# A change to a kernel

A Trainium2 kernel in raw Bass. Each change is traced through the code before it is run; then its result is given, and at the end why.

## The inputs

From the reference program:

~~~python
D_MODEL = 2048
BATCH = 1
SEQ = 256
DEPTH = 2
GRID_W = 64
CTX_LEN = 256
N_MIXERS = 2
N_SSD = (DEPTH + 1) // 2
N_MLA = DEPTH // 2
SSD_EXPAND = 2
D_INNER = SSD_EXPAND * D_MODEL
SSD_HEAD_DIM = 64
SSD_HEADS = D_INNER // SSD_HEAD_DIM
SSD_GROUPS = 8
SSD_STATE = 128
SSD_CONV = 5
SSD_CHUNK = 128
SSD_GN = SSD_GROUPS * SSD_STATE
CONV_CH = D_INNER + 2 * SSD_GN
SSD_IN = 2 * D_INNER + 2 * SSD_GN + 2 * SSD_HEADS
DT_MIN = 1e-3
DT_MAX = 1e-1
MLA_HEADS = 16
Q_RANK = 512
KV_RANK = 512
QK_NOPE = 128
QK_ROPE = 64
V_DIM = 128
MLA_GATE = MLA_HEADS * V_DIM
MLA_IN = Q_RANK + KV_RANK + QK_ROPE + MLA_GATE
ATTN_BLOCK = 128
ROPE_BASE = 10000.0
ALPHA = (2 * DEPTH) ** 0.25
BETA = (8 * DEPTH) ** -0.25
LN_EPS = 1e-5
RMS_EPS = 1e-6
kernel_name = 'hybrid_ssd_mla_deepnorm_prefix'
_drawn_inputs = setup_inputs
def setup_inputs(seed: int = 0) -> dict:
    key = jax.random.key(seed)
    ks = iter(jax.random.split(key, 40))
    def nrm(shape, scale):
        return jax.random.normal(next(ks), shape, jnp.float32) * scale
    def unif(shape, lo, hi):
        return jax.random.uniform(next(ks), shape, jnp.float32, lo, hi)
    dt0 = jnp.exp(unif((N_SSD, 2, SSD_HEADS), math.log(DT_MIN), math.log(DT_MAX)))
    return {
        'x': nrm((BATCH, SEQ, D_MODEL), 1.0),
        'c': nrm((BATCH, D_MODEL), 1.0),
        'ctx': nrm((BATCH, CTX_LEN, D_MODEL), 1.0),
        'c_ctx': nrm((D_MODEL,), 1.0),
        'ada_w': nrm((DEPTH, D_MODEL, 3 * D_MODEL), D_MODEL ** -0.5),
        'ada_b': nrm((DEPTH, 3 * D_MODEL), 0.02),
        'ln_g': 1.0 + nrm((DEPTH, D_MODEL), 0.05),
        'ln_b': nrm((DEPTH, D_MODEL), 0.02),
        'ssd_w_in': nrm((N_SSD, D_MODEL, SSD_IN), D_MODEL ** -0.5),
        'ssd_conv_w': nrm((N_SSD, SSD_CONV, CONV_CH), SSD_CONV ** -0.5),
        'ssd_conv_b': nrm((N_SSD, CONV_CH), 0.02),
        'ssd_dt_bias': dt0 + jnp.log(-jnp.expm1(-dt0)),
        'ssd_a_log': jnp.log(unif((N_SSD, 2, SSD_HEADS), 1.0, 16.0)),
        'ssd_d': 1.0 + nrm((N_SSD, SSD_HEADS), 0.1),
        'ssd_norm_w': 1.0 + nrm((N_SSD, D_INNER), 0.05),
        'ssd_w_out': nrm((N_SSD, D_INNER, D_MODEL), BETA * D_INNER ** -0.5),
        'mla_w_in': nrm((N_MLA, D_MODEL, MLA_IN), D_MODEL ** -0.5),
        'mla_q_norm': 1.0 + nrm((N_MLA, Q_RANK), 0.05),
        'mla_kv_norm': 1.0 + nrm((N_MLA, KV_RANK), 0.05),
        'mla_w_uq': nrm((N_MLA, Q_RANK, MLA_HEADS * (QK_NOPE + QK_ROPE)), Q_RANK ** -0.5),
        'mla_w_ukv': nrm((N_MLA, KV_RANK, MLA_HEADS * (QK_NOPE + V_DIM)), KV_RANK ** -0.5),
        'mla_w_o': nrm((N_MLA, MLA_GATE, D_MODEL), BETA * MLA_GATE ** -0.5),
    }
def setup_inputs(seed=0):
    import zlib
    import numpy as np
    out = dict(_drawn_inputs(seed))
    spreads = {}
    factors = {'ctx': 3.468,
     'ada_b': 5.238,
     'ssd_conv_b': 8.0,
     'ssd_d': 8.0,
     'ssd_norm_w': 5.28,
     'mla_q_norm': 8.0,
     'mla_kv_norm': 8.0}
    for name, (base, spread) in spreads.items():
        noise = np.random.default_rng([zlib.crc32(name.encode()), seed]).standard_normal(out[name].shape)
        drawn = base * np.exp(spread * noise) if base else spread * noise
        out[name] = __import__('jax').numpy.asarray(drawn.astype(out[name].dtype))
    for name, factor in factors.items():
        out[name] = (out[name] * factor).astype(out[name].dtype)
    return out
~~~

## The kernel

This version passes the check below. Parts that the changes do not touch are left out, as marked.

~~~python
from contextlib import ExitStack
import numpy as np
import concourse.bass as bass
from concourse import mybir
F32 = mybir.dt.float32
F32R = mybir.dt.float32r
ALU = mybir.AluOpType
ACT = mybir.ActivationFunctionType
AX = mybir.AxisListType
P = 128
D = 2048
KT = D // P
T = 512
TC = 256
NC = T // P
GROUPS = 8
GT = 4
HG = 8
HD = 64
TAPS = 5
RING = 4
# ... lines 22 to 30 left out
WOUT_AT = DT_UNITS + GROUPS * PROJ_UNITS
WOUT_UNITS = 16
EARLY = WOUT_UNITS - 2
EARLY_FROM = 4
MLA_AT = WOUT_AT + 4 * WOUT_UNITS
GATE_UNITS = 32
LATENT_UNITS = 18
HEAD_AT = MLA_AT + GATE_UNITS + LATENT_UNITS
HEAD_UNITS = 7
WO_AT = HEAD_AT + 4 * HEAD_UNITS
WO_UNITS = 8
# ... lines 42 to 48 stand in the diff
ADA_K = D // GROUPS
ADA_UNITS = 16
ADA_DOTS = 8
CONV_AT = 0
NORM_AT = CONV_AT + GROUPS * 36
# ... lines 54 to 61 left out
DT_ROW, WST_ROW, ECS_ROW, ETOT_ROW, A_ROW, D_ROW = 0, 8, 16, 24, 32, 40
TAB_ROWS = 41
LINKS_PER_GROUP = 60
STEPS = [(0, 0), (0, 1), (0, 2), (0, 3), (1, 1), (1, 0), (1, 3), (1, 2)]
DIAG = [0, 1, 3, 2]
# ... lines 67 to 72 stand in the diff
        self.eng, self.sem, self.base, self.n = eng, sem, 0, 0
    def link(self, ins):
        self.n += 1
        ins.then_inc(self.sem, 1)
        self.eng.wait_ge(self.sem, self.base + self.n)
    def enter(self, i, start, per):
        self.base, self.n = i * per + start, 0
    def leave(self, turns, start, per):
        assert self.n == per, f"{self.n} links in a turn"
        self.base, self.n = start + turns * per, 0
def program(nc, hbm):
    with ExitStack() as ctx:
        def sem(name):
            return ctx.enter_context(nc.semaphore(name))
        place = [-(-nc.sbuf_base // 32) * 32]
        def sb(name, shape, dtype=F32):
            t = nc.alloc_sbuf_tensor_at(name, [P] + shape, dtype, offset=place[0])
            place[0] += int(np.prod(shape)) * 4
            place[0] = -(-place[0] // 32) * 32
            assert place[0] <= nc.sbuf_usable_end, (name, place[0])
            return t
# ... lines 94 to 97 left out
        ident = sb("ident", [P])
# ... lines 99 to 101 left out
        cond = sb("cond", [KT, 2])
        mod0 = sb("mod0", [32, 2])
        modl = sb("modl", [64, 2])
        us = sb("us", [KT, 2])
        ub = sb("ub", [KT, 2])
        stat = sb("stat", [64])
        region_u = place[0]
# ... lines 109 to 115 stand in the diff
        place[0] = region_l
        ada = sb("ada", [2, 4, ADA_K])
        condg = sb("condg", [2, ADA_K])
        part = sb("part", [ADAL, 2])
        sz = sb("sz", [NC, T])
        region_y = place[0]
        pad = sb("pad", [2, 2, TC + TAPS - 1])
        xbc = sb("xbc", [6, T])
        after_xbc = place[0]
# ... lines 125 to 141 left out
        place[0] = region_u
        y_all = sb("y_all", [2 * KT, T])
        place[0] = region_l
        r_c = sb("r_c", [2, D])
        place[0] = region_y
# ... lines 147 to 149 left out
        r_x = sb("r_x", [2, D])
# ... lines 151 to 153 left out
        place[0] = region_rows
        rows0 = sb("rows0", [2, D])
        utmp1 = sb("utmp1", [2, T])
        bn = sb("bn", [NC, 24])
        place[0] = region_l
# ... lines 159 to 162 left out
        kr = sb("kr", [T])
        assert place[0] <= region_y + 16384
        place[0] = region_rows
# ... lines 166 to 173 left out
        place[0] = region_u
        og_hi = sb("og_hi", [HEADS, TC], F32R)
        og_lo = sb("og_lo", [HEADS, TC], F32R)
        region_h = place[0]
        qn = sb("qn", [4, TC])
        qr = sb("qr", [2, TC])
        qrt = sb("qrt", [2, TC])
        kn = sb("kn", [4, T])
        v = sb("v", [NC, T])
        prob = sb("prob", [2, T])
# ... lines 184 to 189 stand in the diff
        tri_loaded = sem("tri_loaded")
        raw_loaded = [sem(f"raw_loaded{q}") for q in range(RING)]
        ada0_loaded = [sem(f"ada0_loaded{q}") for q in range(ADA0_RING)]
        ada_loaded = [sem(f"ada_loaded{q}") for q in range(2)]
        hi_ready, lo_ready, w_used = sem("hi_ready"), sem("lo_ready"), sem("w_used")
        ada0_pe, ada0_dve, ada_used = sem("ada0_pe"), sem("ada0_dve"), sem("ada_used")
# ... lines 196 to 199 left out
        utmp_ready, uhi_ready, u_ready = sem("utmp_ready"), sem("uhi_ready"), sem("u_ready")
# ... lines 201 to 221 left out
        yhi_ready, ylo_ready, wo_full, wo_taken = (
            sem("yhi_ready"), sem("ylo_ready"), sem("wo_full"), sem("wo_taken"))
        rows0_loaded, lnvar_ready, lnroot_ready, ln_ready = (
            sem("rows0_loaded"), sem("lnvar_ready"), sem("lnroot_ready"), sem("ln_ready"))
        rt_full, rt_taken = sem("rt_full"), sem("rt_taken")
        x1_ready, trig_loaded = sem("x1_ready"), sem("trig_loaded")
        g1_full, g1_taken = sem("g1_full"), sem("g1_taken")
# ... lines 229 to 235 left out
        hq_full, hq_act, hq_dve = sem("hq_full"), sem("hq_act"), sem("hq_dve")
        qrot_full, qr_ready = sem("qrot_full"), sem("qr_ready")
        s_full, max_ready, p_ready, p_scaled = (
            sem("s_full"), sem("max_ready"), sem("p_ready"), sem("p_scaled"))
# ... lines 240 to 242 left out
        out_taken, rows1_loaded, fvar_ready, froot_ready, out_ready, stored = (
            sem("out_taken"), sem("rows1_loaded"), sem("fvar_ready"), sem("froot_ready"),
            sem("out_ready"), sem("stored"))
        dve_step, act_step = sem("dve_step"), sem("act_step")
        block = ctx.enter_context(nc.Block())
        @block.sync
        def _(sp):
# ... lines 250 to 254 left out
            sp.dma_start(cond_rows[:], hbm["cond_rows"].to_broadcast([P, 2, D])).then_inc(cond_loaded, 16)
            for t in range(ADA0):
                if t >= ADA0_RING:
                    if t - ADA0_RING in ADA0_ON_PE:
                        sp.wait_ge(ada0_pe, ADA0_ON_PE.index(t - ADA0_RING) + 1)
                    else:
                        sp.wait_ge(ada0_dve, ADA0_ON_DVE.index(t - ADA0_RING) + 1)
                sp.dma_start(ada0[:, t % ADA0_RING], hbm["ada0"][t].rearrange("p (k n) -> p k n", k=KT)).then_inc(
# ... lines 263 to 271 left out
            sp.wait_ge(u_ready, KT)
            sp.dma_start(y[:, 0, 0:128], hbm["dt_bias"].to_broadcast([P, 128])).then_inc(rows_loaded, 16)
            sp.dma_start(y[:, 1, 0:128], hbm["a_log"].to_broadcast([P, 128])).then_inc(rows_loaded, 16)
            sp.dma_start(tab[:, D_ROW, :], hbm["d_skip"].to_broadcast([P, 64])).then_inc(rows_loaded, 16)
# ... lines 276 to 284 left out
            def load_cond(g):
                if not isinstance(g, int) or g > 0:
                    sp.wait_ge(ada_used, g * ADA_UNITS * ADA_DOTS)
                sp.dma_start(condg[:], hbm["cond_groups"][g].to_broadcast([P, 2, ADA_K])).then_inc(condg_loaded, 16)
# ... lines 289 to 318 left out
            for n, rows in enumerate((r_c, r_x)):
                sp.dma_start(rows[:], hbm["x_tm"][2 * n:2 * n + 2].rearrange("c p n -> p c n")).then_inc(
                    res_loaded, 16)
            with sp.Fori(0, (MLA_AT + RING - late) // RING) as i:
                for q in range(RING):
                    load_unit(i * RING + (late + q), (late + q) % RING)
            sp.wait_ge(wo_taken, NC * 4)
            for n in range(2):
                sp.dma_start(rows0[:, n, :], hbm["ln_rows"][0, n].to_broadcast([P, D])).then_inc(rows0_loaded, 16)
            sp.dma_start(trig[:], hbm["trig"]).then_inc(trig_loaded, 16)
            sp.dma_start(rot[:], hbm["consts"][2]).then_inc(rot_loaded, 16)
            with sp.Fori(0, (UNITS - MLA_AT - RING) // RING - 1) as i:
                for q in range(RING):
                    load_unit(i * RING + (MLA_AT + RING + q), (MLA_AT + q) % RING)
            sp.wait_ge(ogl_ready, HEADS)
            for n in range(2):
                sp.dma_start(rows1[:, n, :], hbm["ln_rows"][1, n].to_broadcast([P, D])).then_inc(rows1_loaded, 16)
            for s in range(MLA_AT + RING * ((UNITS - MLA_AT - RING) // RING), UNITS):
                load_unit(s, s % RING)
            for c in range(2):
                sp.wait_ge(out_ready, c + 1)
                sp.dma_start(hbm["out"][0, c * P:c * P + P, :], r_x[:, c]).then_inc(stored, 16)
            sp.wait_ge(stored, 32)
        @block.gpsimd
        def _(pool):
            def low(s, slot):
# ... lines 345 to 352 stand in the diff
                    h, odd = divmod(j, 2)
                    if odd and h < 8:
                        c = DIAG[h // 2]
                        pool.wait_ge(slice_ready, g + 1)
                        pool.wait_ge(seg_full, g * 8 + h)
                        for n, a in enumerate((a_hi, a_lo)):
                            for d in range(2):
                                heads = a[:, 2 * c + d, h % 2 * 4:h % 2 * 4 + 4].bitcast(F32)
                                ins = nc.gpsimd.tensor_tensor(
                                    am[:, n, d], tri[:, d].bitcast(F32).unsqueeze(1).to_broadcast([P, 4, P]),
                                    heads.unsqueeze(2).to_broadcast([P, 4, P]), ALU.mult)
                        ins.then_inc(am_ready, 1)
                    if proj:
                        low(g * PROJ_UNITS + (ahead + j), (ahead + j) % RING)
                    elif 0 <= j - EARLY_FROM < EARLY:
                        s = WOUT_AT + SPLIT_AHEAD + j - EARLY_FROM
                        low(s, s % RING)
            pool.wait_ge(consts_ready, 1)
            group(0, True)
            with pool.Fori(1, GROUPS - 1) as i:
# ... lines 373 to 382 stand in the diff
            step = Step(act, act_step)
            def split_high(s, slot, turn=None, first=False):
                act.wait_ge(raw_loaded[slot], 16 * turn)
                if not first:
# ... lines 387 to 398 left out
            for s in range(SPLIT_AHEAD):
                split_at(0, s, None)
            for k in range(KT):
                act.wait_ge(utmp_ready, k + 1)
                nc.scalar.activation(u_hi[:, k], utmp0[:, k % 2], ACT.Copy).then_inc(uhi_ready, 1)
            split_at(0, SPLIT_AHEAD, None)
            split_at(1, SPLIT_AHEAD, None)
            act.wait_ge(rows_loaded, 48)
            nc.scalar.activation(y[:, 2, 0:128], y[:, 1, 0:128], ACT.Exp).then_inc(arow_exp, 1)
            act.wait_ge(dt_abs, 1)
            nc.scalar.activation(xw[:], y[:, 3], ACT.Exp, scale=-1.0).then_inc(dt_exp, 1)
# ... lines 410 to 426 left out
            for j in range(PROJ_UNITS):
# ... lines 428 to 430 left out
                if j == 5:
                    act.wait_ge(cs_diff, 1)
                    nc.scalar.activation(tab[:, ECS_ROW:ECS_ROW + 8].rearrange("p r h -> p (r h)"), ps[:, 5], ACT.Exp).then_inc(cs_exp, 1)
                    nc.scalar.activation(tab[:, ETOT_ROW:ETOT_ROW + 8].rearrange("p r h -> p (r h)"), ps[:, 6], ACT.Exp).then_inc(cs_exp, 1)
                    nc.scalar.activation(xw[:], xw[:], ACT.Exp).then_inc(cs_exp, 1)
# ... lines 436 to 440 left out
            def group(g, proj):
                for j in range(PROJ_UNITS):
# ... lines 443 to 474 left out
                    if j % 2 == 0 and 2 <= j < 18:
# ... lines 476 to 478 left out
                        nc.scalar.activation(em[:, h % 2].rearrange("p a n -> p (a n)"), ps[:, 4 + h % 2],
                                             ACT.Exp).then_inc(decay_ready, 1)
                    if j in (13, 15, 17, 19):
# ... lines 482 to 484 left out
                        nc.scalar.activation(sz[:, c], y[:, c], ACT.Square,
                                             accum_out=stat[:, c:c + 1]).then_inc(sq_done, 1)
                act.wait_ge(var_ready, g + 1)
                nc.scalar.activation(stat[:, 8:12], stat[:, 4:8], ACT.Sqrt).then_inc(root_ready, 1)
# ... lines 489 to 516 left out
            act.wait_ge(lnvar_ready, 1)
            nc.scalar.activation(stat[:, 20:24], stat[:, 16:20], ACT.Sqrt).then_inc(lnroot_ready, 1)
            for k in range(KT):
                act.wait_ge(utmp_ready, KT + k + 1)
                nc.scalar.activation(u_hi[:, k], utmp1[:, k % 2], ACT.Copy).then_inc(uhi_ready, 1)
            with act.Fori(0, 4) as i:
                for t in range(4):
# ... lines 524 to 526 left out
                    act.wait_ge(w_used, i * 8 + (MLA_AT + 2 * t + 2))
# ... lines 528 to 530 left out
            for j in range(LATENT_UNITS):
                s = lat + j + SPLIT_AHEAD
                split_high(s, s % RING, turn=s // RING + 1)
                if j % 2 == 1:
# ... lines 535 to 538 left out
                    if t < 4:
                        src, dst = ps[:, 4 + t, 0:TC], cq[:, t]
                    elif t < 8:
                        src, dst = ps[:, t - 4], ckv[:, t - 4]
                    else:
                        src, dst = ps[:, 4], kr[:]
                    nc.scalar.activation(dst, src, ACT.Copy).then_inc(lat_taken, 1)
                    if t < 8:
# ... lines 547 to 549 left out
                        nc.scalar.activation(sq[:, t % 2, 0:n], src, ACT.Square).then_inc(sq_ready, 1)
# ... lines 551 to 554 left out
            for t in range(8):
                act.wait_ge(cn_ready, t + 1)
                src, dst = (cq[:, t], cq_hi[:, t]) if t < 4 else (ckv[:, t - 4], ckv_hi[:, t - 4])
                nc.scalar.activation(dst, src, ACT.Copy).then_inc(chi_ready, 1)
            for b in range(4):
                for j in range(HEAD_UNITS):
                    s = HEAD_AT + b * HEAD_UNITS + j + SPLIT_AHEAD
                    split_high(s, s % RING, turn=s // RING + 1)
                    if j < 2:
                        act.wait_ge(w_used, s - SPLIT_AHEAD + 1)
                        act.wait_ge(s_full, 8 * b)
                        nc.scalar.activation(qn[:, 2 * j:2 * j + 2].rearrange("p a n -> p (a n)"), ps[:, j], ACT.Copy).then_inc(hq_act, 1)
                    if j in (3, 4):
                        act.wait_ge(w_used, s - SPLIT_AHEAD + 1)
                        for n in range(2):
                            nc.scalar.activation(kn[:, 2 * (j - 3) + n], ps[:, 3 + 2 * (j - 3) + n], ACT.Copy).then_inc(hq_act, 1)
                act.wait_ge(w_used, HEAD_AT + HEAD_UNITS * (b + 1))
                act.wait_ge(o_full, 4 * b)
                for n in range(2):
                    nc.scalar.activation(v[:, n], ps[:, n], ACT.Copy).then_inc(hq_act, 1)
                def exp_scores(n):
                    m = 8 * b + n
# ... lines 577 to 583 stand in the diff
                    nc.scalar.activation(og_hi[:, 4 * b + hh], sq[:, hh % 2, 0:TC], ACT.Copy).then_inc(ogh_ready, 1)
                for n in range(8):
                    exp_scores(n)
                    if n % 2 == 1 and n >= 3:
                        gated_high(n // 2 - 1)
                gated_high(3)
            with act.Fori(0, 3) as i:
                for u in range(WO_UNITS):
                    s = WO_AT + u + SPLIT_AHEAD
                    split_high(i * WO_UNITS + s, s % RING, turn=i * (WO_UNITS // RING) + (s // RING + 1))
            for s in range(WO_AT + 3 * WO_UNITS + SPLIT_AHEAD, UNITS):
                split_high(s, s % RING, turn=s // RING + 1)
            act.wait_ge(fvar_ready, 1)
            nc.scalar.activation(stat[:, 28:30], stat[:, 24:26], ACT.Sqrt).then_inc(froot_ready, 1)
        @block.vector
        def _(dve):
            step = Step(dve, dve_step)
            link = step.link
# ... lines 602 to 605 left out
            link(vec.tensor_copy(tri[:].rearrange("p a b -> p (a b)"), utmp0[:, 0, 0:256]))
            link(vec.tensor_copy(strict[:].rearrange("p a b -> p (a b)"), utmp0[:, 0, 256:512]))
            vec.memset(stat[:], 0.0).then_inc(consts_ready, 1)
            dve.wait_ge(cond_ready, 2)
            flat_w = lambda ap: ap.rearrange("p k n -> p (k n)")
            for t in ADA0_ON_DVE:
                dve.wait_ge(ada0_loaded[t % ADA0_RING], 16 * (t // ADA0_RING + 1))
                for s in range(2):
                    ins = vec.scalar_tensor_tensor(
                        out=flat_w(ps[:, 0:4]), in0=flat_w(ada0[:, t % ADA0_RING]), scalar=1.0,
# ... lines 616 to 618 left out
                ins.then_inc(ada0_dve, 1)
                dve.wait_ge(ada0_dve, ADA0_ON_DVE.index(t) + 1)
# ... lines 621 to 624 left out
            link(vec.tensor_tensor(mod0[:], mod0[:],
                                   par[:, ADA0_AT:ADA0_AT + 32].unsqueeze(2).to_broadcast([P, 32, 2]), ALU.add))
            link(vec.tensor_copy(modl[:], par[:, ADAL_AT:ADAL_AT + ADAL].unsqueeze(2).to_broadcast([P, ADAL, 2])))
            link(vec.tensor_scalar(mod0[:, 16:32], mod0[:, 16:32], 1.0, None, ALU.add))
            def modulate(n, k, dst, src, scale, shift):
                if n >= 2:
                    dve.wait_ge(u_ready, n - 1)
                for s in range(2):
                    ins = vec.tensor_scalar(dst[:, s * TC:s * TC + TC], src[:, s * TC:s * TC + TC],
                                            scale[:, s:s + 1], shift[:, s:s + 1], ALU.mult, ALU.add)
# ... lines 635 to 649 stand in the diff
            chunks = lambda ap: ap.rearrange("p (c h) -> p c h", c=NC)
            dve.wait_ge(w_used, DT_UNITS)
            dve.wait_ge(rows_loaded, 48)
            link(vec.tensor_tensor(chunks(tmp[:]), ps[:, 0:4, 0:128],
                                   y[:, 0, 0:128].unsqueeze(1).to_broadcast([P, NC, 128]), ALU.add))
# ... lines 655 to 680 left out
            def conv_weights(g_next):
                if isinstance(g_next, int):
                    src = par[:, CONV_AT + 36 * g_next:CONV_AT + 36 * g_next + 36]
                else:
                    src = par[:, bass.ds(g_next * 36 + CONV_AT, 36)]
# ... lines 686 to 705 left out
            def y_low(count, u):
                dve.wait_ge(yhi_ready, count)
                u = u % WOUT_UNITS
                vec.tensor_tensor(yr_lo[:, u % 2], y_all[:, 2 * u:2 * u + 2], yr_hi[:, u % 2].bitcast(F32),
                                  ALU.subtract).then_inc(ylo_ready, 1)
            def group(g, proj):
                if isinstance(g, int):
                    src = tab[:, :, g * HG:g * HG + HG]
                    nsrc = par[:, NORM_AT + GT * g:NORM_AT + GT * g + GT]
                else:
                    src = tab[:, :, bass.ds(g * HG, HG)]
# ... lines 717 to 720 left out
                vec.tensor_tensor(a_lo[:], gt[:, A_ROW:A_ROW + 8], a_hi[:].bitcast(F32),
                                  ALU.subtract).then_inc(slice_ready, 1)
# ... lines 723 to 820 left out
                vec.tensor_tensor(modl[:], modl[:], part[:], ALU.add).then_inc(ada_taken, 1)
            group(0, True)
            start = step.base + step.n
            with dve.Fori(1, GROUPS - 1) as i:
                step.enter(i - 1, start, LINKS_PER_GROUP)
                group(i, True)
            step.leave(GROUPS - 2, start, LINKS_PER_GROUP)
# ... lines 828 to 838 left out
            def add_block(block, bank):
                col = bass.ds(block * T, T)
                for c in range(NC):
                    dve.wait_ge(w_used, block * WOUT_UNITS + (WOUT_AT + WOUT_UNITS))
                    link(vec.tensor_tensor(wtmp[:, c % 2], ps[:, bank + c], gate0[:, c // 2, col], ALU.mult))
# ... lines 844 to 873 stand in the diff
            link(vec.tensor_scalar(us[:], modl[:, 32:48], 1.0, None, ALU.add))
            link(vec.tensor_tensor(ub[:], us[:], par[:, LNB_AT:LNB_AT + 16].unsqueeze(2).to_broadcast([P, KT, 2]), ALU.mult))
            link(vec.tensor_tensor(ub[:], ub[:], modl[:, 16:32], ALU.add))
            link(vec.tensor_tensor(us[:], us[:], par[:, LNG_AT:LNG_AT + 16].unsqueeze(2).to_broadcast([P, KT, 2]), ALU.mult))
            dve.wait_ge(ln_ready, 4)
# ... lines 879 to 887 stand in the diff
                ins = vec.tensor_tensor(r_x[:, c], r_x[:, c], rows0[:, 1], ALU.add)
            ins.then_inc(x1_ready, 1)
            for b in range(4):
                dve.wait_ge(g1_full, b + 1)
                vec.tensor_copy(gate1[:, b * T:b * T + T], ps[:, 4 + b]).then_inc(g1_taken, 1)
# ... lines 893 to 897 left out
            for m in range(2):
# ... lines 899 to 901 left out
                for t in range(4):
                    src = (cq, ckv)[m][:, t]
                    w = par[:, (QN_AT, KVN_AT)[m] + t:(QN_AT, KVN_AT)[m] + t + 1]
                    dve.wait_ge(lat_taken, 4 * m + t + 1)
                    vec.scalar_tensor_tensor(out=src, in0=src, scalar=w, in1=rsd[:, m, 0:n], op0=ALU.mult,
                                             op1=ALU.mult).then_inc(cn_ready, 1)
                for t in range(4):
                    hi, lo = ((cq_hi, cq_lo), (ckv_hi, ckv_lo))[m]
                    dve.wait_ge(chi_ready, 4 * m + t + 1)
                    vec.tensor_tensor(lo[:, t], (cq, ckv)[m][:, t], hi[:, t].bitcast(F32),
                                      ALU.subtract).then_inc(clo_ready, 1)
# ... lines 913 to 915 left out
            link(vec.tensor_tensor(kr[:, TC:T], kr[:, TC:T], trig[:, 0], ALU.mult))
            vec.tensor_tensor(kr[:, TC:T], kr[:, TC:T], sq[:, 0, 0:TC], ALU.add).then_inc(kr_ready, 1)
            for b in range(4):
                dve.wait_ge(w_used, HEAD_AT + HEAD_UNITS * b + 3)
                dve.wait_ge(s_full, 8 * b)
                vec.tensor_copy(qr[:].rearrange("p a n -> p (a n)"), ps[:, 2]).then_inc(hq_dve, 1)
# ... lines 922 to 927 left out
                both = lambda ap: ap.unsqueeze(1).to_broadcast([P, 2, TC])
                vec.tensor_tensor(qrt[:], ps[:, 7].rearrange("p (a n) -> p a n", a=2), both(trig[:, 1]), ALU.mult)
                link(vec.tensor_tensor(qr[:], qr[:], both(trig[:, 0]), ALU.mult))
                vec.tensor_tensor(qr[:], qr[:], qrt[:], ALU.add).then_inc(qr_ready, 1)
# ... lines 932 to 938 stand in the diff
                    m = 8 * b + n
                    dve.wait_ge(p_ready, m + 1)
                    link(vec.reciprocal(stat[:, 40 + n:41 + n], stat[:, 40 + n:41 + n]))
                    vec.tensor_scalar(prob[:, n % 2], prob[:, n % 2], stat[:, 40 + n:41 + n], None,
# ... lines 943 to 950 left out
                def gate_output(hh):
                    hd = 4 * b + hh
# ... lines 953 to 955 left out
                    vec.tensor_tensor(sq[:, hh % 2, 0:TC], ps[:, 7, 0:TC], gates[:, hd], ALU.mult).then_inc(o_taken, 1)
                    dve.wait_ge(ogh_ready, hd + 1)
                    vec.tensor_tensor(og_lo[:, hd], sq[:, hh % 2, 0:TC], og_hi[:, hd].bitcast(F32),
                                      ALU.subtract).then_inc(ogl_ready, 1)
# ... lines 960 to 968 left out
            dve.wait_ge(g1_taken, 4)
            dve.wait_ge(x1_ready, 1)
            vec.memset(stat[:, 63:64], 0.0).then_inc(out_taken, 4)
            for nb in range(4):
                for c in range(2):
                    dve.wait_ge(w_used, WO_AT + WO_UNITS * (nb + 1))
                    cols = slice(nb * T, nb * T + T)
                    link(vec.tensor_tensor(sq[:, c], ps[:, 2 * (nb % 2) + c], gate1[:, cols], ALU.mult))
# ... lines 977 to 984 stand in the diff
                                       stat[:, 56 + c:57 + c], ALU.subtract, ALU.mult))
                link(vec.tensor_tensor(r_x[:, c], r_x[:, c], rows1[:, 0], ALU.mult))
                vec.tensor_tensor(r_x[:, c], r_x[:, c], rows1[:, 1], ALU.add).then_inc(out_ready, 1)
        @block.tensor
        def _(pe):
            mm = nc.tensor.matmul
            def product(out, lhs, rhs, first, last):
                mm(out, lhs[0], rhs[0], start=first, stop=False)
                mm(out, lhs[0], rhs[1], start=False, stop=False)
                return mm(out, lhs[1], rhs[0], start=False, stop=last)
            def weights(slot, cols):
                view = lambda w: w[:, slot].rearrange("p (k n) -> p k n", n=cols)
                return view(w_hi), view(w_lo)
            pe.wait_ge(cond_ready, 1)
            for t in ADA0_ON_PE:
                pe.wait_ge(ada0_loaded[t % ADA0_RING], 16 * (t // ADA0_RING + 1))
                for k in range(KT):
# ... lines 1002 to 1015 stand in the diff
            def project(g, j):
                pe.wait_ge(lo_ready, PROJ_UNITS * g + (DT_UNITS + j + 1))
                slot = (DT_UNITS + j) % RING
                if j < 12:
                    t, half = divmod(j, 2)
                    w = weights(slot, P)
                    if half == 0:
# ... lines 1023 to 1026 left out
                    for k in range(8):
                        kt = half * 8 + k
                        ins = product(ps[:, t % 4], (w[0][:, k], w[1][:, k]), (u_hi[:, kt], u_lo[:, kt]),
                                      kt == 0, kt == KT - 1)
                else:
# ... lines 1032 to 1035 left out
                    for c in range(NC):
                        for k in range(2):
                            kt = 2 * u + k
                            cols = slice(c * P, c * P + P)
# ... lines 1040 to 1042 left out
            for j in range(PROJ_UNITS):
                project(0, j)
                if j == 3:
                    pe.wait_ge(a_ready, 1)
                    pe.wait_ge(consts_ready, 1)
                    rows = tab[:, A_ROW:A_ROW + 8].rearrange("p (c d) h -> p c d h", d=2)
# ... lines 1049 to 1053 left out
            def scan(g, j):
# ... lines 1055 to 1085 left out
                n, half = divmod(j - 3, 2)
                if 3 <= j < 19 and half == 0 and n in READS_STATE:
                    c = STEPS[n][1]
                    pe.wait_ge(state_ready, 6 * g + len([m for m in MAKES_STATE if m < n]))
                    mm(ps[:, 7], ccur[:, c * P:c * P + P], state[:], start=True, stop=True).then_inc(yo_full, 1)
                if 3 <= j < 19 and half == 1 and n in MAKES_STATE:
# ... lines 1092 to 1097 left out
                    mm(ps[:, 7], btok[:, c], xw[:], start=True, stop=True).then_inc(st_full, 1)
# ... lines 1099 to 1108 left out
            def wout_unit(block, u, bank):
                pe.wait_ge(ylo_ready, block * WOUT_UNITS + (u + 1))
                pe.wait_ge(lo_ready, block * WOUT_UNITS + (WOUT_AT + u + 1))
                w = weights((WOUT_AT + u) % RING, T)
                for c in range(NC):
                    if u == 0 and bank:
                        pe.wait_ge(wo_taken, block * NC + (c + 1 - NC))
                    cols = slice(c * P, c * P + P)
# ... lines 1117 to 1121 left out
            def group(g, proj):
# ... lines 1123 to 1132 left out
                for k in range(GT):
                    for c in range(NC):
                        ins = nc.tensor.transpose(ps[:, 4 + k, c * P:c * P + P], y[:, c, k * P:k * P + P], ident[:])
# ... lines 1136 to 1138 left out
            with pe.Fori(1, GROUPS - 1) as i:
# ... lines 1140 to 1143 left out
            for s in range(2):
                if s == 1:
                    pe.wait_ge(g0_taken_act, 4)
                for t in range(KT):
                    ins = mm(ps[:, 4 + t // 4, t % 4 * P:t % 4 * P + P],
                             modl[:, t, s:s + 1].to_broadcast([P, P]), ident[:], start=True, stop=True)
# ... lines 1150 to 1153 left out
            with pe.Fori(1, 4) as i:
                for u in range(WOUT_UNITS):
                    wout_unit(i, u, 4)
            pe.wait_ge(ln_ready, 4)
            for k in range(KT):
                if k >= 4:
                    pe.wait_ge(utmp_ready, KT + k - 3)
                for c in range(NC):
                    ins = nc.tensor.transpose(ps[:, k % 4, c * P:c * P + P],
                                              (r_c, r_x)[c // 2][:, c % 2, k * P:k * P + P], ident[:])
                ins.then_inc(rt_full, 1)
            for t in range(KT):
                ins = mm(ps[:, 4 + t // 4, t % 4 * P:t % 4 * P + P],
# ... lines 1167 to 1173 stand in the diff
                        pe.wait_ge(gt_taken, i * 4 + 1)
                    for half in range(2):
                        s = MLA_AT + 2 * t + half
                        pe.wait_ge(lo_ready, i * 8 + (s + 1))
# ... lines 1178 to 1183 stand in the diff
                pe.wait_ge(gt_taken, i * 4 + 2)
            def sum_squares(t):
                m, q = divmod(t, 4)
                n = (TC, T)[m]
                pe.wait_ge(sq_ready, t + 1)
                mm(ps[:, SUM_BANK[m], 0:n], ones[:], sq[:, t % 2, 0:n], start=(q == 0), stop=(q == 3)).then_inc(sq_used, 1)
            pe.wait_ge(g1_taken, 4)
            pe.wait_ge(gt_taken, HEADS)
            for j in range(LATENT_UNITS):
                t, half = divmod(j, 2)
                s = MLA_AT + GATE_UNITS + j
                pe.wait_ge(lo_ready, s + 1)
                if t == 7 and half == 0:
                    pe.wait_ge(msv_ready, 1)
                if t == 8 and half == 0:
                    pe.wait_ge(sq_ready, 1)
                w = weights(s % RING, P)
                lo = TC if t < 4 else 0
                out = ps[:, 4 + t, 0:TC] if t < 4 else ps[:, t - 4] if t < 8 else ps[:, 4]
                for k in range(8):
                    kt = half * 8 + k
                    ins = product(out, (w[0][:, k], w[1][:, k]), (u_hi[:, kt, lo:T], u_lo[:, kt, lo:T]),
                                  kt == 0, kt == KT - 1)
                ins.then_inc(w_used, 1)
                if half == 1 and t >= 1:
# ... lines 1209 to 1211 left out
            mm(ps[:, 7, 0:TC], rot[:], kr[:, TC:T], start=True, stop=True).then_inc(krot_full, 1)
            for b in range(4):
                at = HEAD_AT + HEAD_UNITS * b
                for j in range(HEAD_UNITS):
                    s = at + j
                    pe.wait_ge(lo_ready, s + 1)
# ... lines 1218 to 1223 stand in the diff
                        pe.wait_ge(clo_ready, 8)
                        pe.wait_ge(p_ready, 8 * b)
                        pe.wait_ge(pt_ready, 8 * b)
                    if j == 5:
                        pe.wait_ge(hq_act, 8 * b + 4)
                        pe.wait_ge(hq_dve, 3 * b + 1)
                    if j < 5:
                        w = weights(s % RING, 2 * P)
                        lat_hi, lat_lo = (cq_hi, cq_lo) if j < 3 else (ckv_hi, ckv_lo)
                        for a in range(2):
                            out = ps[:, j, a * TC:a * TC + TC] if j < 3 else ps[:, 3 + 2 * (j - 3) + a]
                            for k in range(4):
                                cols = slice(a * P, a * P + P)
                                ins = product(out, (w[0][:, k, cols], w[1][:, k, cols]),
                                              (lat_hi[:, k], lat_lo[:, k]), k == 0, k == 3)
                    else:
                        w = weights(s % RING, T)
                        for c in range(NC):
                            cols = slice(c * P, c * P + P)
                            for k in range(2):
                                kt = 2 * (j - 5) + k
                                ins = product(ps[:, c], (ckv_hi[:, kt, cols], ckv_lo[:, kt, cols]),
                                              (w[0][:, k], w[1][:, k]), kt == 0, kt == 3)
                    ins.then_inc(w_used, 1)
                    if j == 4:
# ... lines 1249 to 1252 left out
                        mm(ps[:, 7], rot[:], qr[:].rearrange("p a n -> p (a n)"), start=True,
                           stop=True).then_inc(qrot_full, 1)
                def scores(n):
                    hh, qt = divmod(n, 2)
# ... lines 1257 to 1267 stand in the diff
                    for c in range(NC):
                        ins = nc.tensor.transpose(ps[:, 6, c * P:c * P + P], prob[:, n % 2, c * P:c * P + P], ident[:])
                    ins.then_inc(pt_full, 1)
                def head_output(hh):
                    pe.wait_ge(pt_ready, 8 * b + 2 * hh + 2)
                    pe.wait_ge(o_taken, 4 * b + hh)
                    pe.wait_ge(hq_act, 8 * b + 8)
                    pe.wait_ge(hq_dve, 3 * b + 3)
                    for c in range(NC):
# ... lines 1277 to 1285 stand in the diff
            pe.wait_ge(ogl_ready, HEADS)
            with pe.Fori(0, 2) as i:
                for b in range(2):
                    pe.wait_ge(out_taken, i * 4 + (2 * b + 2))
                    for u in range(WO_UNITS):
# ... lines 1291 to 1293 left out
                        for c in range(2):
                            cols = slice(c * P, c * P + P)
                            for k in range(2):
                                kt = 2 * u + k
                                ins = product(ps[:, 2 * b + c], (og_hi[:, kt, cols], og_lo[:, kt, cols]),
                                              (w[0][:, k], w[1][:, k]), kt == 0, kt == KT - 1)
# ... lines 1300 to 1322 left out
def _layout(inp):
# ... lines 1324 to 1336 left out
    kr = m_in[:, 1024:1088]
# ... lines 1338 to 1360 left out
    for g in range(GROUPS):
        cols = np.concatenate([np.arange(g * T, (g + 1) * T), inner + np.arange(g * P, (g + 1) * P),
# ... lines 1363 to 1391 left out
~~~

## The check

Each version is built for the chip and then run in the instruction-level simulator with its race detector on. The run must end, and the outputs must be finite and agree with the reference within bounds. A version can fail by a data race, a semaphore race, a deadlock, NaN or inf, wrong values, a read of memory that it has not written, or a refusal by the build. The simulator fills memory that was never written with NaN and refuses most reads of bytes that still belong to an earlier tile. The race detector takes semaphore waits and drains, with what follows from them, as order. Queue order serves between TensorE's matmuls and transposes, except in the row-tile case below; on another engine it does not order a compute instruction's write after an earlier compute instruction's read, whatever the distance. It also counts as data races, when nothing orders them, two engines on one PSUM bank and 32-partition quadrant, reads included; two matmuls from different row tiles of one tiling mode into one bank and quadrant; and two Pool instructions in which different Q7 cores both read or both write the same 16 partitions, the cores being counted from each operand's start partition. A wait on an engine's compute instruction covers its earlier compute instructions. Most reads of SBUF or PSUM bytes last written under another tensor's name are refused, padding included.

## Change 1, to the kernel above

~~~diff
--- before.py
+++ after.py
@@ -42,7 +42,7 @@
 UNITS = WO_AT + 4 * WO_UNITS
 SPLIT_AHEAD = 3
 ADA0 = 32
-ADA0_RING = 4
+ADA0_RING = 8
 ADA0_ON_PE = [t for t in range(ADA0) if t % 8 in (2, 5, 7)]
 ADA0_ON_DVE = [t for t in range(ADA0) if t not in ADA0_ON_PE]
 ADAL = 64
@@ -67,6 +67,7 @@
 READS_STATE = [n for n in range(8) if n not in (0, 4)]
 MAKES_STATE = [n for n in range(8) if n not in (3, 7)]
 SUM_BANK = [3, 6]
+SCORE_BANK = [4, 5, 0, 1]
 X_BANK = [6, 7, 4, 5]
 class Step:
     def __init__(self, eng, sem):
@@ -109,7 +110,9 @@
         u_hi = sb("u_hi", [KT, T], F32R)
         u_lo = sb("u_lo", [KT, T], F32R)
         region_l = place[0]
+        place[0] = region_u
         ada0 = sb("ada0", [ADA0_RING, KT, P])
+        place[0] = region_l
         cond_rows = sb("cond_rows", [2, D])
         xcm = sb("xcm", [KT, T])
         utmp0 = sb("utmp0", [2, T])
@@ -184,6 +187,7 @@
         prob_t = sb("prob_t", [NC, TC])
         place[0] = region_h
         rows1 = sb("rows1", [2, D])
+        bn_out = sb("bn_out", [2, 24])
         ps = ctx.enter_context(nc.psum_tensor("ps", [P, 8, T], F32))
         par_loaded, const_loaded, xcm_loaded, rows_loaded = (
             sem("par_loaded"), sem("const_loaded"), sem("xcm_loaded"), sem("rows_loaded"))
@@ -345,8 +349,15 @@
                 pool.wait_ge(hi_ready, s + 1)
                 nc.gpsimd.tensor_tensor(w_lo[:, slot], raw[:, slot], w_hi[:, slot].bitcast(F32),
                                         ALU.subtract).then_inc(lo_ready, 1)
+            def low_u(layer, buffers):
+                for k in range(KT):
+                    pool.wait_ge(uhi_ready, layer * KT + k + 1)
+                    nc.gpsimd.tensor_tensor(u_lo[:, k], buffers[:, k % 2], u_hi[:, k].bitcast(F32),
+                                            ALU.subtract).then_inc(u_ready, 1)
             ahead = DT_UNITS + PROJ_UNITS + SPLIT_AHEAD
             for s in range(ahead):
+                if s == SPLIT_AHEAD:
+                    low_u(0, utmp0)
                 low(s, s % RING)
             def group(g, proj):
                 for j in range(PROJ_UNITS):
@@ -373,10 +384,17 @@
                 group(i, True)
             group(GROUPS - 1, False)
             at = WOUT_AT + SPLIT_AHEAD + EARLY
-            with pool.Fori(0, (UNITS - at) // RING) as i:
+            end = MLA_AT + SPLIT_AHEAD
+            with pool.Fori(0, (end - at) // RING) as i:
                 for q in range(RING):
                     low(i * RING + (at + q), (at + q) % RING)
-            for s in range(UNITS - (UNITS - at) % RING, UNITS):
+            for s in range(end - (end - at) % RING, end):
+                low(s, s % RING)
+            low_u(1, utmp1)
+            with pool.Fori(0, (UNITS - end) // RING) as i:
+                for q in range(RING):
+                    low(i * RING + (end + q), (end + q) % RING)
+            for s in range(UNITS - (UNITS - end) % RING, UNITS):
                 low(s, s % RING)
         @block.scalar
         def _(act):
@@ -577,7 +595,7 @@
                     act.wait_ge(max_ready, m + 1)
                     if m >= 2:
                         act.wait_ge(pt_full, m - 1)
-                    nc.scalar.activation(prob[:, n % 2], ps[:, 4 + n % 2], ACT.Exp, bias=stat[:, 32 + n:33 + n],
+                    nc.scalar.activation(prob[:, n % 2], ps[:, SCORE_BANK[n % 4]], ACT.Exp, bias=stat[:, 32 + n:33 + n],
                                          scale=SCALE, accum_out=stat[:, 40 + n:41 + n]).then_inc(p_ready, 1)
                 def gated_high(hh):
                     act.wait_ge(o_taken, 4 * b + hh + 1)
@@ -635,15 +653,9 @@
                     if s == 0:
                         link(ins)
                 return ins.then_inc(utmp_ready, 1)
-            def low_u(n, k, src):
-                dve.wait_ge(uhi_ready, n + 1)
-                vec.tensor_tensor(u_lo[:, k], src, u_hi[:, k].bitcast(F32), ALU.subtract).then_inc(u_ready, 1)
             dve.wait_ge(xcm_loaded, 16)
             for k in range(KT):
                 modulate(k, k, utmp0[:, k % 2], xcm[:, k], mod0[:, 16 + k], mod0[:, k])
-                if k:
-                    low_u(k - 1, k - 1, utmp0[:, (k - 1) % 2])
-            low_u(KT - 1, KT - 1, utmp0[:, (KT - 1) % 2])
             dve.wait_ge(u_ready, KT)
             link(vec.memset(pad[:, :, :, 0:2], 0.0))
             vec.memset(pad[:, :, :, 2 + TC:4 + TC], 0.0).then_inc(pads_clear, 1)
@@ -844,30 +856,31 @@
                     rows = (r_c if c < 2 else r_x)[:, c % 2, col]
                     vec.scalar_tensor_tensor(out=rows, in0=rows, scalar=ALPHA, in1=wtmp[:, c % 2],
                                              op0=ALU.mult, op1=ALU.add).then_inc(wo_taken, 1)
+                for c in range(NC):
+                    dve.wait_ge(wo_taken, block * NC + (c + 1))
+                    ins = vec.bn_stats(bn[:, c, bass.ds(block * 6, 6)], (r_c if c < 2 else r_x)[:, c % 2, col])
+                link(ins)
             add_block(0, 0)
             start = step.base + step.n
             with dve.Fori(1, 3) as i:
-                step.enter(i - 1, start, NC)
+                step.enter(i - 1, start, NC + 1)
                 for u in range(WOUT_UNITS):
                     y_low(i * WOUT_UNITS + (u + 3), u + 2)
                 add_block(i, 4)
-            step.leave(2, start, NC)
+            step.leave(2, start, NC + 1)
             for u in range(WOUT_UNITS - 2):
                 y_low(3 * WOUT_UNITS + u + 3, u + 2)
             add_block(3, 4)
-            def normalise(rows, n, var_sem, root_sem, at):
+            def normalise(stats, n, var_sem, root_sem, at):
                 for c in range(n):
-                    for q in range(4):
-                        ins = vec.bn_stats(bn[:, c, 6 * q:6 * q + 6], rows[c][:, q * T:q * T + T])
-                    link(ins)
-                    link(vec.bn_aggr(stat[:, 48 + 2 * c:50 + 2 * c], bn[:, c]))
+                    link(vec.bn_aggr(stat[:, 48 + 2 * c:50 + 2 * c], stats[:, c]))
                     ins = vec.tensor_scalar(stat[:, at + c:at + c + 1], stat[:, 49 + 2 * c:50 + 2 * c], LN_EPS, None, ALU.add)
                 ins.then_inc(var_sem, 1)
                 dve.wait_ge(root_sem, 1)
                 link(vec.reciprocal(stat[:, 56:56 + n], stat[:, at + 4:at + 4 + n]))
             dve.wait_ge(wo_taken, NC * 4)
             rows = [r_c[:, 0], r_c[:, 1], r_x[:, 0], r_x[:, 1]]
-            normalise(rows, 4, lnvar_ready, lnroot_ready, 16)
+            normalise(bn, 4, lnvar_ready, lnroot_ready, 16)
             for c in range(4):
                 vec.tensor_scalar(rows[c], rows[c], stat[:, 48 + 2 * c:49 + 2 * c], stat[:, 56 + c:57 + c],
                                   ALU.subtract, ALU.mult).then_inc(ln_ready, 1)
@@ -879,9 +892,6 @@
             for k in range(KT):
                 dve.wait_ge(rt_full, k + 1)
                 modulate(KT + k, k, utmp1[:, k % 2], ps[:, k % 4], us[:, k], ub[:, k])
-                if k:
-                    low_u(KT + k - 1, k - 1, utmp1[:, (k - 1) % 2])
-            low_u(2 * KT - 1, KT - 1, utmp1[:, (KT - 1) % 2])
             dve.wait_ge(rows0_loaded, 32)
             for c in range(2):
                 link(vec.tensor_tensor(r_x[:, c], r_x[:, c], rows0[:, 0], ALU.mult))
@@ -932,7 +942,7 @@
                 def max_scores(n):
                     m = 8 * b + n
                     dve.wait_ge(s_full, m + 1)
-                    link(vec.reduce_max(stat[:, 32 + n:33 + n], ps[:, 4 + n % 2], AX.X))
+                    link(vec.reduce_max(stat[:, 32 + n:33 + n], ps[:, SCORE_BANK[n % 4]], AX.X))
                     vec.tensor_scalar(stat[:, 32 + n:33 + n], stat[:, 32 + n:33 + n], -SCALE, None,
                                       ALU.mult).then_inc(max_ready, 1)
                 def scale_probs(n):
@@ -977,8 +987,11 @@
                     ins = vec.scalar_tensor_tensor(out=r_x[:, c, cols], in0=r_x[:, c, cols], scalar=ALPHA,
                                                    in1=sq[:, c], op0=ALU.mult, op1=ALU.add)
                     ins.then_inc(out_taken, 1)
-            dve.wait_ge(out_taken, 12)
-            normalise([r_x[:, 0], r_x[:, 1]], 2, fvar_ready, froot_ready, 24)
+                for c in range(2):
+                    dve.wait_ge(out_taken, 4 + 2 * nb + c + 1)
+                    ins = vec.bn_stats(bn_out[:, c, 6 * nb:6 * nb + 6], r_x[:, c, cols])
+                link(ins)
+            normalise(bn_out, 2, fvar_ready, froot_ready, 24)
             dve.wait_ge(rows1_loaded, 32)
             for c in range(2):
                 link(vec.tensor_scalar(r_x[:, c], r_x[:, c], stat[:, 48 + 2 * c:49 + 2 * c],
@@ -1002,14 +1015,15 @@
                     ins = mm(ps[:, 7, 2 * t:2 * t + 2], ada0[:, t % ADA0_RING, k], cond[:, k],
                              start=(k == 0), stop=(k == KT - 1))
                 ins.then_inc(ada0_pe, 1)
-            pe.wait_ge(u_ready, KT)
+            pe.wait_ge(ada0_dve, len(ADA0_ON_DVE))
             for half in range(2):
                 pe.wait_ge(lo_ready, half + 1)
                 w = weights(half, P)
-                for c in range(NC):
-                    cols = slice(c * P, c * P + P)
-                    for k in range(8):
-                        kt = half * 8 + k
+                for k in range(8):
+                    kt = half * 8 + k
+                    pe.wait_ge(u_ready, kt + 1)
+                    for c in range(NC):
+                        cols = slice(c * P, c * P + P)
                         ins = product(ps[:, c, 0:P], (u_hi[:, kt, cols], u_lo[:, kt, cols]),
                                       (w[0][:, k], w[1][:, k]), kt == 0, kt == KT - 1)
                 ins.then_inc(w_used, 1)
@@ -1167,7 +1181,6 @@
                          modl[:, 48 + t, 1:2].to_broadcast([P, P]), ident[:], start=True, stop=True)
                 if t % 4 == 3:
                     ins.then_inc(g1_full, 1)
-            pe.wait_ge(u_ready, 2 * KT)
             with pe.Fori(0, 4) as i:
                 for t in range(4):
                     if t == 2:
@@ -1178,6 +1191,8 @@
                         w = weights(s % RING, P)
                         for k in range(8):
                             kt = half * 8 + k
+                            if t == 0:
+                                pe.wait_ge(u_ready, KT + kt + 1)
                             ins = product(ps[:, t, 0:TC], (w[0][:, k], w[1][:, k]),
                                           (u_hi[:, kt, TC:T], u_lo[:, kt, TC:T]), kt == 0, kt == KT - 1)
                         ins.then_inc(w_used, 1)
@@ -1218,6 +1233,7 @@
                     if j == 0:
                         pe.wait_ge(clo_ready, 4)
                         pe.wait_ge(hq_act, 8 * b)
+                        pe.wait_ge(p_ready, 8 * b)
                         pe.wait_ge(hq_dve, 3 * b)
                         pe.wait_ge(lat_taken, 8)
                     if j == 3:
@@ -1257,11 +1273,13 @@
                     if n == 0:
                         pe.wait_ge(hq_act, 8 * b + 6)
                         pe.wait_ge(qr_ready, b + 1)
-                    pe.wait_ge(p_ready, 8 * b + max(n - 1, 0))
+                        pe.wait_ge(hq_act, 8 * b + 8)
+                    if n >= 4:
+                        pe.wait_ge(p_ready, 8 * b + n - 3)
                     q = slice(qt * P, qt * P + P)
                     half = slice(64 * (hh % 2), 64 * (hh % 2) + 64)
-                    mm(ps[:, 4 + n % 2], qn[:, hh, q], kn[:, hh], start=True, stop=False)
-                    mm(ps[:, 4 + n % 2], qr[half, hh // 2, q], kr[half, :], start=False, stop=True).then_inc(s_full, 1)
+                    mm(ps[:, SCORE_BANK[n % 4]], qn[:, hh, q], kn[:, hh], start=True, stop=False)
+                    mm(ps[:, SCORE_BANK[n % 4]], qr[half, hh // 2, q], kr[half, :], start=False, stop=True).then_inc(s_full, 1)
                 def transpose_probs(n):
                     pe.wait_ge(p_scaled, 8 * b + n + 1)
                     pe.wait_ge(pt_ready, 8 * b + n)
@@ -1277,9 +1295,10 @@
                         ins = mm(ps[:, 7, 0:TC], v[:, c, hh * P:hh * P + P], prob_t[:, c], start=(c == 0), stop=(c == 3))
                     ins.then_inc(o_full, 1)
                 scores(0)
+                scores(1)
                 for n in range(8):
-                    if n < 7:
-                        scores(n + 1)
+                    if n < 6:
+                        scores(n + 2)
                     transpose_probs(n)
                     if n % 2 == 1:
                         head_output(n // 2)
~~~

### Trace

**Step 1. The hunks in order.**
- `ADA0_RING` goes from 4 to 8.
- `SCORE_BANK = [4, 5, 0, 1]` is new.
- `ada0` moves to `region_u`; `cond_rows`, `xcm` and `utmp0` shift down.
- `bn_out` [2, 24] is placed after `rows1`.
- Pool takes over `low_u` for both layers, and its unit loop is split at `end = MLA_AT + 3`.
- The exp on ACT reads a score bank from the list.
- DVE loses its `low_u`.
- `bn_stats` moves into `add_block`, with NC + 1 links per turn; `normalise` takes finished statistics.
- The layer-1 DVE `low_u` goes.
- `max_scores` changes bank.
- The output stage takes its statistics per `nb`.
- PE's first projection waits on `ada0_dve`, then on `u_ready` per k.
- PE's `pe.wait_ge(u_ready, 2 * KT)` goes; a wait per k at `t == 0` replaces it.
- A `p_ready` wait is added at `j == 0`.
- Scores run two ahead over four banks.

**Step 2. The ada0 ring.** A slot has 16·128·4 = 8 KiB, so eight slots take 64 KiB, exactly `u_hi` plus `u_lo` (32 KiB each). Trip t = 8 reuses slot 0 after `ADA0_ON_DVE.index(0) + 1`; t = 10 reuses slot 2 after `ADA0_ON_PE.index(2) + 1`; t = 31 follows t = 23. Each reuse follows consumption. ACT writes `u_hi[:, 0]` only after `utmp_ready` 1, which DVE gives after its own ada0 work. Its join with PE's ada0 reads stands in lines 621 to 624, left out. Every `u_hi[:, k]` and `u_lo[:, k]` is written under its own name before PE reads it.

**Step 3. The bytes at region_l.** `cond_rows` is at 0 to 16 KiB, `xcm` at 16 to 48, `utmp0` at 48 to 52. Can `pad`, `y` or `condg` land on them too soon? DVE's `dve.wait_ge(u_ready, KT)` precedes the pads, and SP's `sp.wait_ge(u_ready, KT)` precedes the `y` loads. Pool's sixteenth increment follows all the utmp0 reads and, through `uhi_ready` and `utmp_ready`, all the xcm reads. Those waits close the printed accesses.

**Step 4. Pool in layer 0.** Pool does units 0, 1, 2, then 16 `low_u`, then unit 3. ACT splits units 0 to 2, writes 16 `u_hi`, then splits unit 3. The orders match. `modulate` at k = 2 waits for `u_ready` 1, the release of utmp0 slot 0; at k = 15 it waits for 14, which covers item 13. There is no cycle. The tensors are in SBUF, which GpSimd may use.

**Step 5. PE's first projection.** DVE's scratch in `ps[:, 0:4]` ends with `ada0_dve` 20, which PE awaits. The k-outer loop keeps four groups open, one per bank, each started at `kt == 0`; their `first_mm` clears do not meet. `w_used` still sits on the last product of a half.

**Step 6. Statistics.** Each `add_block` makes 4 + 1 links, and `step.enter` and `step.leave` both use NC + 1. `bn_stats` waits for `wo_taken` `block * NC + (c + 1)` before reading the rows; blocks 0 to 3 fill columns 0 to 23. `bn` is now written while gate0 and wtmp are live; their places are in lines left out. `bn_out` overlies the start of `v`; its first write follows `w_used` of a WO unit, issued after PE's last read of `v`. In the output stage, nb = 0 waits for 5 and 6, and nb = 3 for 11 and 12, against a total of 4 + 8.

**Step 7. Score banks.** n = 2 writes bank 0, where V was projected. `hq_act` grows by 2 + 4 + 2 per b, and the added wait for `8 * b + 8` covers ACT's copies from banks 0 and 1. n = 4 reuses bank 4 after `p_ready` `8b + 1`, so after exp 0, which itself follows max 0. n = 7 reuses bank 1 after `8b + 4`, exp 3. The next b writes bank 0 at `j == 0` after `p_ready` `8 * b`. PE reaches `scores(4)` after `transpose_probs(1)`, which already needed exp 1, so the look-ahead adds no cycle.

**Step 8. The removed layer-1 wait.** What did `pe.wait_ge(u_ready, 2 * KT)` protect besides `u_lo`? PE transposes into `ps[:, k % 4, ...]`, and DVE reads the same banks in

`modulate(KT + k, k, utmp1[:, k % 2], ps[:, k % 4], us[:, k], ub[:, k])`.

Trips on PE:
- k = 4 waits for `utmp_ready` KT + 1: bank 0 released by modulate 0.
- k = 8 waits for KT + 5: modulate 4 done.
- k = 15 waits for KT + 12: modulates 0 to 11 done.

So when the transposes finish, modulates 12, 13, 14 and 15, reading banks 0, 1, 2 and 3, need not have run.

The g1 matmuls that follow write banks 4 to 7 and carry no new wait. The gate loop then starts at i = 0, t = 0, half = 0, k = 0. Its output is `ps[:, t, 0:TC]`, bank 0, with kt = 0 and `start` true. Its waits are `lo_ready` `MLA_AT + 1` and `u_ready` `KT + 1`.

**Step 9. Does either wait order modulate 12?** `u_ready` KT + 1 is Pool's increment for item 0 of layer 1. It implies `uhi_ready` KT + 1 and `utmp_ready` KT + 1, so modulate 0 only. Pool finishes unit MLA_AT in its loop up to `end = MLA_AT + 3`, before `low_u(1, utmp1)`, so `lo_ready` says nothing of modulate 12 either. Only a later trip, kt = 12, waits for `u_ready` KT + 13. By then twelve k values have been written into bank 0.

Modulate 12 also reads columns 0 to 255 there, the bytes the first matmul overwrites. In the old code 32 counts on `u_ready` implied all sixteen modulates. Nothing printed on PE replaces that: `gt_taken` is awaited only at `t == 2`. Bank 1 is covered, because by t = 1 both halves of t = 0 have waited to KT + 16. The fault is in bank 0.

**Step 10. Is it only theoretical?** Modulate 12 cannot start before transpose 12, which waits for `utmp_ready` KT + 9, and it follows modulate 11 in DVE's queue. After modulate 11, PE needs only transpose 15 and the g1 matmuls before it reaches bank 0, while modulate 12 still waits for `u_ready` KT + 11 from Pool. No chain orders the pair on any schedule. The Trainium skill's PSUM page says that two engines on one bank and quadrant at once raise a collision and must be kept apart by semaphores.

**Step 11. A second place.** DVE no longer awaits the last utmp1 readers (items 14 and 15 on ACT and Pool) before writing `gate1`. Whether those bytes meet depends on lines left out, so no verdict rests on it.

**Step 12. Weighing.** The ring, the statistics and the score banks hold as far as the printed lines show. The unordered pair in bank 0, PE's first layer-1 gate matmul against DVE's modulate 12 read, has no semaphore path, and the race detector should report it before any wrong value is compared. The forecast is a data race.

Verdict before the run: it fails with a data race (chance of passing: 4 in 100).

### Result

The version failed with a data race.

~~~text
PsumBankConflict: PSUM bank conflict (core 0): PE WRITE(ps) and the earlier DVE READ(ps) both use PSUM bank 0, partitions 0-31, and nothing orders them: the earlier instruction is DVE instruction #2552 and engine PE is only synchronized with DVE instructions through #2550.
Prior Instruction I-5696 : DVE TensorScalarPtr wait:S[dve_step]>=583 out=[dt.float32@utmp1_99_set+256:[[1024, 128], [1, 256]]] in=[dt.float32@ps_set+256:[[4096, 128], [1, 256]], dt.float32@us_60_set+25:[[32, 128], [1, 1]], dt.float32@ub_61_set+25:[[32, 128], [1, 1]]] op0=AluOpType.mult reverse0=False op1=AluOpType.add reverse1=False apply_transpose=False is_tensor_scalar_addr=False is_scalar_tensor_tensor=False is_tensor_tensor_scan=False negate_second_output=False  update:S[utmp_ready]++1
Current Instruction I-9929 :  PE Matmult wait:S[u_ready]>=17 out=[dt.float32@ps_set:[[4096, 128], [1, 256]]] in=[dt.float32r@u_hi_63_set+256:[[8192, 128], [1, 256]], dt.float32r@w_hi_50_set+2048:[[4096, 128], [1, 128]]] start_tensor_calc=True stop_tensor_calc=False tile_size=(128, 128) tile_position=(0, 0) 
~~~

## Why change 1 failed

Another version passed the same check. Against the failing version:

~~~diff
--- before.py
+++ after.py
@@ -891,7 +891,7 @@
             dve.wait_ge(ln_ready, 4)
             for k in range(KT):
                 dve.wait_ge(rt_full, k + 1)
-                modulate(KT + k, k, utmp1[:, k % 2], ps[:, k % 4], us[:, k], ub[:, k])
+                modulate(KT + k, k, utmp1[:, k % 2], ps[:, 4 + k % 4], us[:, k], ub[:, k])
             dve.wait_ge(rows0_loaded, 32)
             for c in range(2):
                 link(vec.tensor_tensor(r_x[:, c], r_x[:, c], rows0[:, 0], ALU.mult))
@@ -1173,14 +1173,9 @@
                 if k >= 4:
                     pe.wait_ge(utmp_ready, KT + k - 3)
                 for c in range(NC):
-                    ins = nc.tensor.transpose(ps[:, k % 4, c * P:c * P + P],
+                    ins = nc.tensor.transpose(ps[:, 4 + k % 4, c * P:c * P + P],
                                               (r_c, r_x)[c // 2][:, c % 2, k * P:k * P + P], ident[:])
                 ins.then_inc(rt_full, 1)
-            for t in range(KT):
-                ins = mm(ps[:, 4 + t // 4, t % 4 * P:t % 4 * P + P],
-                         modl[:, 48 + t, 1:2].to_broadcast([P, P]), ident[:], start=True, stop=True)
-                if t % 4 == 3:
-                    ins.then_inc(g1_full, 1)
             with pe.Fori(0, 4) as i:
                 for t in range(4):
                     if t == 2:
@@ -1202,7 +1197,11 @@
                 n = (TC, T)[m]
                 pe.wait_ge(sq_ready, t + 1)
                 mm(ps[:, SUM_BANK[m], 0:n], ones[:], sq[:, t % 2, 0:n], start=(q == 0), stop=(q == 3)).then_inc(sq_used, 1)
-            pe.wait_ge(g1_taken, 4)
+            for t in range(KT):
+                ins = mm(ps[:, 4 + t // 4, t % 4 * P:t % 4 * P + P],
+                         modl[:, 48 + t, 1:2].to_broadcast([P, P]), ident[:], start=True, stop=True)
+                if t % 4 == 3:
+                    ins.then_inc(g1_full, 1)
             pe.wait_ge(gt_taken, HEADS)
             for j in range(LATENT_UNITS):
                 t, half = divmod(j, 2)
@@ -1212,6 +1211,8 @@
                     pe.wait_ge(msv_ready, 1)
                 if t == 8 and half == 0:
                     pe.wait_ge(sq_ready, 1)
+                if t < 4 and half == 0:
+                    pe.wait_ge(g1_taken, t + 1)
                 w = weights(s % RING, P)
                 lo = TC if t < 4 else 0
                 out = ps[:, 4 + t, 0:TC] if t < 4 else ps[:, t - 4] if t < 8 else ps[:, 4]
~~~

The change removed `pe.wait_ge(u_ready, 2 * KT)`, which in the passing kernel held PE until all sixteen modulates had run. Transpose 15 waits only for `utmp_ready` KT + 12, so modulates 0 to 11 are known done. The gate loop's first matmul writes `ps[:, t, 0:TC]`, bank 0, after `lo_ready` `MLA_AT + 1` and `u_ready` KT + 1 = 17, neither of which covers modulate 12.

The message names that wait, and the pair: `us_60_set+25` is k = 12, s = 1, so the DVE instruction #2552 is modulate 12's second half, reading columns 256 to 511 of bank 0. PE is ordered only through #2550, which fits modulate 11. The bytes reported are disjoint; the bank and quadrant are shared. The unreported first half reads columns 0 to 255, the bytes PE overwrites.

The repair puts transposes and modulates in banks `4 + k % 4`, away from the gate banks 0 to 3. The g1 matmuls move after the gate loop, whose waits reach `u_ready` 32, and the latent units wait for `g1_taken`. That cures the pair.

The deciding rule, one bank and quadrant for two engines, is in the message and on the PSUM page. By that page a chip would be harmed when the accesses overlap (collision, wrong reads), and an early matmul would replace modulate 12's input; not run there.

The trace in hindsight. Steps 8 and 9 decided it: "modulates 0 to 11 done" against a first wait of `u_ready` KT + 1. The message bears both out, naming modulate 12 through the column half that step 9 did not cite.

Step 9 is false in "`gt_taken` is awaited only at `t == 2`": PE also has `pe.wait_ge(gt_taken, i * 4 + 2)` at the end of each turn and `pe.wait_ge(gt_taken, HEADS)` later. Both follow the first bank 0 write, so the finding stands.

Steps 2, 6 and 11 leaned on left-out lines. Step 11's doubt, gate1 against the last utmp1 readers, is absent from the passing version: `g1_full` now follows waits up to `u_ready` 32. Whether the bytes met in the failing version stays open.

To carry over. When one wait for a whole stage is split into waits per item, list everything the old count implied, PSUM bank reuse included, and check that the first item's wait still covers the last readers of the bank that it writes.
